# A change to a kernel

A Trainium2 kernel in Tile. Each change is traced through the code before it is run; then its result is given, and at the end why.

## The inputs

From the reference program:

~~~python
D_MODEL = 1024
BATCH = 1
SEQ = 256
DEPTH = 2
CHUNK = 64
Q_BLOCK = 128
ROPE_THETA = 10000.0
LN_EPS = 1e-5
RMS_EPS = 1e-6
DN_ALPHA = (2 * DEPTH) ** 0.25
DN_BETA = (8 * DEPTH) ** -0.25
N_MIXERS = 2
N_MLA = (DEPTH + 1) // 2
N_DSA = DEPTH // 2
MLA_HEADS = 8
MLA_NOPE = 128
MLA_ROPE = 64
MLA_V = 128
MLA_Q_RANK = 384
MLA_KV_RANK = 256
MLA_IN = MLA_Q_RANK + MLA_KV_RANK + MLA_ROPE
DSA_HEADS = 8
DSA_HEAD_DIM = D_MODEL // DSA_HEADS
IDX_HEADS = 8
IDX_DIM = 64
DSA_TOPK_MAX = 256
DSA_HD = DSA_HEADS * DSA_HEAD_DIM
DSA_IN = 3 * DSA_HD + IDX_HEADS * IDX_DIM + IDX_DIM + IDX_HEADS
PEER_HEADS = 8
PEER_NKEYS = 128
PEER_EXPERTS = PEER_NKEYS * PEER_NKEYS
PEER_QDIM = 256
PEER_TOPK = 16
PEER_TOK_BLOCK = 128
HEAD_DIM = 64
SB_HEADS = 8
MOBA_HEADS = 8
SB_WIDTH = SB_HEADS * HEAD_DIM
MOBA_WIDTH = MOBA_HEADS * HEAD_DIM
SB_Q_BLOCK = 128
MOBA_BLOCK = 256
MOBA_TOPK = 3
MOBA_Q_CHUNK = 128
ROPE_THETA_2 = 500000.0
ROPE_DIM = HEAD_DIM // 4
_drawn_inputs = setup_inputs
def setup_inputs(seed=0):
    out = dict(first_inputs(seed))
    for name, value in second_inputs(seed + 1).items():
        if name != "x":
            out[name + "_2"] = value
    return out
def setup_inputs(seed=0):
    import zlib
    import numpy as np
    out = dict(_drawn_inputs(seed))
    spreads = {}
    factors = {'mla_q_norm': 8.0, 'mla_kv_norm': 8.0}
    for name, (base, spread) in spreads.items():
        noise = np.random.default_rng([zlib.crc32(name.encode()), seed]).standard_normal(out[name].shape)
        drawn = base * np.exp(spread * noise) if base else spread * noise
        out[name] = __import__('jax').numpy.asarray(drawn.astype(out[name].dtype))
    for name, factor in factors.items():
        out[name] = (out[name] * factor).astype(out[name].dtype)
    return out
~~~

## The kernel

This version passes the check below. Parts that the changes do not touch are left out, as marked.

~~~python
import math
from contextlib import ExitStack, nullcontext
import numpy as np
import concourse.bass as bass
import concourse.tile as tile
from concourse import mybir
F32 = mybir.dt.float32
F32R = mybir.dt.float32r
BF = mybir.dt.bfloat16
F16 = mybir.dt.float16
U32 = mybir.dt.uint32
AF = mybir.ActivationFunctionType
# ... lines 13 to 16 left out
T = 256
# ... lines 18 to 24 left out
class Stream:
# ... lines 26 to 33 left out
        self.tc, self.nsplit, self.tail, self.pri = tc, nsplit, None, 0
    def _load(self, upto):
        while self.loads <= min(upto, len(self.plan) - 1):
            ap = self.plan[self.loads][1]
            r = self.raw.tile([128, 1024], F32, name="raw")
            self.last = self.nc.sync.dma_start(r[:, :ap.shape[-1]], ap)
            self.raws[self.loads] = r
            self.loads += 1
    def _split(self, upto):
        nc = self.nc
        while self.splits <= min(upto, len(self.plan) - 1):
# ... lines 45 to 49 left out
            with self.tc.high_priority(offset=self.pri):
                hi = pool.tile([128, 1024], F32R, name="whi")
                lo = pool.tile([128, 1024], F32R, name="wlo")
                nc.scalar.activation(hi[:, :w], r[:, :w], AF.Copy)
                eng = nc.gpsimd if self.plan[i][2] else nc.vector
                eng.tensor_tensor(lo[:, :w], r[:, :w], hi[:, :w].bitcast(F32), ALU.subtract)
            self.parts[i] = (hi, lo)
            self.splits += 1
            self._load(i + self.nraw)
    def group(self, keys):
# ... lines 60 to 63 left out
        return [self.parts.pop(i + j) for j in range(n)]
    def get(self, key):
# ... lines 66 to 69 left out
        return self.parts.pop(i)
FFN_OUT = {3: (0,), 4: (1, 2), 5: (3, 4), **{c: (c - 1,) for c in range(6, 19)}}
DOWN_ORDER = list(range(4, 128)) + list(range(4))
def make_plan(I, stages):
    plan = []
    def add(key, ap, pool=False, tail=False):
        plan.append((key, ap, pool, tail))
    for s in stages:
        if s == "mla":
            for k in range(8):
                add("mla_in", I["mla_in"][k], False, k > 4)
            for k in range(2):
                add("ukv_v", I["ukv_v"][k])
            add("uq_rope", I["uq_rope"][:, 0:1024])
            add("uq_rope", I["uq_rope"][:, 1024:1536])
# ... lines 85 to 95 stand in the diff
            l = int(s[4])
            for k in range(4):
                add("peer_q0", I["peer_q0"][l, k])
# ... lines 99 to 105 stand in the diff
            l = int(s[3])
            for nm in ("q_mb", "k_mb", "v_mb"):
                for k in range(4):
                    add(nm, I[nm][l, k])
            for nm in ("q_sb", "k_sb"):
                for k in range(4):
                    add(nm, I[nm][l, k])
            for k in range(4):
                add("v_sb", I["v_sb"][l, k])
            for k in range(16):
                add("gates", I["gates"][l, k])
            for k in range(8):
                add("branch", I["branch"][l, k])
            for k in range(8):
                add("w_out", I["w_out"][l, k], False, k > 3)
        elif s[:3] == "ffn":
            l = int(s[3])
            for k in range(4):
                add("ffn_in", I["ffn_in"][l, k])
            for c in range(2, 22):
                add("ffn_gate", I["ffn_gate"][l, c - 2])
                add("ffn_up", I["ffn_up"][l, c - 2])
                for k in FFN_OUT.get(c, ()):
                    add("ffn_down", I["ffn_down"][l, k])
            for c in range(18, 22):
                add("ffn_down", I["ffn_down"][l, c], False, True)
    return plan
class Build:
    def __init__(self, ctx, tc, I, out, stages):
        self.ctx, self.tc, self.nc, self.I, self.out = ctx, tc, tc.nc, I, out
        nc = tc.nc
        self.cst = ctx.enter_context(tc.tile_pool(name="cst", bufs=1))
        self.big = ctx.enter_context(tc.tile_pool(name="big", bufs=2))
        self.ps = ctx.enter_context(tc.tile_pool(name="ps", bufs=1, space=PSUM))
        self.dram = ctx.enter_context(tc.tile_pool(name="dram", bufs=1, space=DRAM))
        self.st = Stream(ctx, tc, make_plan(I, stages))
# ... lines 142 to 149 left out
        self.bg = []
    def acc(self):
        return self.ps.tile([128, 512], F32, name="acc", tag="acc", bufs=4)
    def acc4(self):
        return [[self.acc() for _ in range(2)] for _ in range(2)]
    def wk(self):
        return self.ps.tile([128, 512], F32, name="wk", tag="wk", bufs=4)
    def mmS(self, out, whi, wlo, xh, xl, nk, off=0):
        mm = self.nc.tensor.matmul
# ... lines 159 to 163 left out
    def mmM(self, outs, whi, wlo, xh, xl, cols, first, last):
        mm = self.nc.tensor.matmul
# ... lines 166 to 171 left out
    HALVES = [slice(0, 512), slice(512, 1024)]
    def proj(self, key, n, kk, cols, accs, xh, xl, each=None, head=1, tail=1):
        k, w = 0, len(cols) // kk
        while k < n:
            m = head if k == 0 else tail if k == n - tail else 1
            parts = self.st.group([key] * m)
            for a in range(2):
                outs = [accs[a][c][:, :cols[c].stop - cols[c].start] for c in range(w)]
                self.mmB([(hi, lo, xh[:, r, a * 128:a * 128 + 128], xl[:, r, a * 128:a * 128 + 128],
                           cols[j * w:j * w + w], r == 0, r == n * kk - 1)
                          for i, (hi, lo) in enumerate(parts) for j in range(kk) for r in ((k + i) * kk + j,)],
                         outs, k == 0 and head > 1)
            k += m
            if each:
                each()
    def mmB(self, jobs, outs, late):
        mm = self.nc.tensor.matmul
        if not late:
            for hi, lo, xh, xl, cols, first, last in jobs:
                if last:
                    for o, c in zip(outs, cols):
                        self.mmM([o], hi, lo, xh, xl, [c], first, last)
                else:
                    self.mmM(outs, hi, lo, xh, xl, cols, first, last)
            return
        for hi, lo, xh, xl, cols, first, last in jobs:
            for w, s in ((hi, first), (lo, False)):
                for o, c in zip(outs, cols):
                    mm(o, xh, w[:, c], start=s, stop=False)
        for hi, lo, xh, xl, cols, first, last in jobs:
            for o, c in zip(outs, cols):
                mm(o, xl, hi[:, c], start=False, stop=last)
    def split(self, pool, src, shape, nm, bufs=None):
# ... lines 205 to 207 left out
        nc.scalar.activation(hi, src, AF.Copy)
        nc.vector.tensor_tensor(lo, src, hi.bitcast(F32), ALU.subtract)
        return hi, lo
    def tick(self, n=1):
        for _ in range(n):
            while self.bg:
                try:
                    next(self.bg[0])
                    break
                except StopIteration:
                    self.bg.pop(0)
    def drain(self):
        while self.bg:
            self.tick()
    def new_xT(self):
        h = self.big.tile([128, 8, T], F32R, name="xTh", tag="big")
        l = self.big.tile([128, 8, T], F32R, name="xTl", tag="big")
        return h, l
    def load_res(self, pool):
# ... lines 227 to 244 stand in the diff
        for g in range(2):
            b = self.wk()
            for j in range(4):
                k = 4 * g + j
                nc.tensor.transpose(b[:, j * 128:j * 128 + 128], z[:, a, k * 128:k * 128 + 128], self.ident)
# ... lines 250 to 262 stand in the diff
        self.gb = self.lnp.tile([128, 2, D], F32, name="gb")
        with self.tc.issue_after(self.st.last.ins) if self.nln == 0 else nullcontext():
            for j in range(2):
                self.nc.sync.dma_start(self.gb[:, j], self.I["ln_rows"][self.nln, j:j + 1, :].to_broadcast([128, D]))
    def layernorm(self, accs, res):
        nc, ln, gb, p = self.nc, self.nln, self.gb, self.lnp
        self.nln += 1
        z = p.tile([128, 2, D], F32, name="z")
        if not self.last:
            self.xh, self.xl = self.new_xT()
        dst = None if self.last else self.dram.tile([T, D], F32, name=f"xd{ln}")
        for a in range(2):
            s6 = p.tile([128, 2, 6], F32, name="s6", bufs=2)
            mv = p.tile([128, 4], F32, name="mv", bufs=2)
            for h in range(2):
                c = self.HALVES[h]
                nc.vector.scalar_tensor_tensor(z[:, a, c], res[:, a, c], ALPHA, accs[a][h],
                                               op0=ALU.mult, op1=ALU.add)
                nc.vector.bn_stats(s6[:, h], z[:, a, c])
            nc.vector.bn_aggr(mv[:, 0:2], s6)
            nc.vector.tensor_scalar(mv[:, 2:3], mv[:, 1:2], 1e-5, None, op0=ALU.add)
            nc.gpsimd.tensor_tensor(mv[:, 3:4], mv[:, 2:3], self.mhalf, ALU.pow)
            for c in self.HALVES:
                nc.vector.scalar_tensor_tensor(z[:, a, c], z[:, a, c], mv[:, 0:1], gb[:, 0, c],
                                               op0=ALU.subtract, op1=ALU.mult)
            for c in self.HALVES:
                nc.vector.scalar_tensor_tensor(z[:, a, c], z[:, a, c], mv[:, 3:4], gb[:, 1, c],
                                               op0=ALU.mult, op1=ALU.add)
# ... lines 291 to 316 left out
    def tpose(self, dst, src, off, n):
        nc = self.nc
        for i in range(0, n, 2):
# ... lines 320 to 326 left out
            if (i // 2) % 2 == 0:
                nc.scalar.activation(o, b[:, :m * 256], AF.Copy)
            else:
                nc.vector.tensor_copy(o, b[:, :m * 256])
    def halves0(self, p, n, nm):
        e = [p.tile([128, n, T], F32, name=f"{nm}{j}") for j in range(2)]
# ... lines 333 to 335 left out
    def softmax(self, p, s, bias0, bias1, scale):
        nc = self.nc
        sm = p.tile([128, 8], F32, name="asm", bufs=3)
        P = p.tile([128, 384], F32, name="P", bufs=3)
        parts = ((bias0, 128, 0), (bias1, 256, 128))
        for j, (bias, w, o) in enumerate(parts):
            nc.vector.tensor_tensor_reduce(P[:, o:o + w], s[:, o:o + w], bias, 1.0, FLOOR, ALU.add, ALU.max, sm[:, j:j + 1])
        nc.vector.tensor_scalar(sm[:, 2:4], sm[:, 0:2], -scale, None, op0=ALU.mult)
        for j, (_, w, o) in enumerate(parts):
            nc.scalar.activation(P[:, o:o + w], P[:, o:o + w], AF.Exp, bias=sm[:, 2 + j:3 + j], scale=scale,
                                 accum_out=sm[:, 4 + j:5 + j])
        nc.vector.reciprocal(sm[:, 6:8], sm[:, 4:6])
        for j, (_, w, o) in enumerate(parts):
            nc.vector.tensor_scalar(P[:, o:o + w], P[:, o:o + w], sm[:, 6 + j:7 + j], None, op0=ALU.mult)
        return P
    def ptrans(self, p, P):
        nc = self.nc
        b = self.wk()
        for j in range(3):
            nc.tensor.transpose(b[:, j * 128:j * 128 + 128], P[:, j * 128:j * 128 + 128], self.ident)
        PT = p.tile([128, 384], F32, name="PT", bufs=2)
        nc.scalar.activation(PT, b[:, :384], AF.Copy)
        return PT
    def pv(self, PT, v, h, dv, out):
        mm = self.nc.tensor.matmul
# ... lines 361 to 370 stand in the diff
            PT[i - 1] = self.ptrans(p, P.pop(i - 1))
            if i in outs:
                self.outp(okey, [O.pop(outs[i])], outs[i], oa)
            o = self.wk()
            self.pv(PT.pop(i - 1), v, i - 1, 128, o[:, :256])
            O[i - 1] = self.split(op, o[:, :256], [128, 256], "oT")
        self.ln_begin()
        self.outp(okey, [O.pop(k) for k in range(4, 8)], 4, oa)
    def outp(self, key, ops, k, oa, n=8):
        parts = self.st.group([key] * len(ops))
        for a in range(2):
            t = slice(a * 128, a * 128 + 128)
            self.mmB([(hi, lo, oh[:, t], ol[:, t], self.HALVES, k + i == 0, k + i == n - 1)
                      for i, ((oh, ol), (hi, lo)) in enumerate(zip(ops, parts))], oa[a], False)
    def mla(self):
        nc, I, st, tc = self.nc, self.I, self.st, self.tc
        with ExitStack() as c0:
            res = self.load_res(c0.enter_context(tc.tile_pool(name="res", bufs=1)))
            st.tail = c0.enter_context(tc.tile_pool(name="tail", bufs=4, side="right"))
            c1 = ExitStack()
            p = c1.enter_context(tc.tile_pool(name="mla", bufs=1))
            mask = p.tile([128, 256], F32, name="cmask")
            nc.gpsimd.dma_start(mask, I["cmask"])
            cos = p.tile([128, 2, 64], F32, name="cos")
            sin = p.tile([128, 2, 64], F32, name="sin")
            nc.gpsimd.dma_start(cos, I["cos64"])
            nc.gpsimd.dma_start(sin, I["sin64"])
            gn = p.tile([128, 640], F32, name="gn")
# ... lines 399 to 405 stand in the diff
            junk = p.tile([128, 384], F32, name="junk", bufs=2)
            srcs = [(1, 384, 256), (0, 0, 384)]
            for a in range(2):
                sm = p.tile([128, 8], F32, name="rsm", bufs=2)
                for j, o, w in srcs:
                    nc.scalar.activation(junk[:, :w], accs[a][j][:, :w], AF.Square, accum_out=sm[:, j:j + 1])
                    nc.vector.tensor_scalar(sm[:, 2 + j:3 + j], sm[:, j:j + 1], 1.0 / w, 1e-6,
                                            op0=ALU.mult, op1=ALU.add)
                nc.gpsimd.tensor_tensor(sm[:, 4:6], sm[:, 2:4], self.mhalf.to_broadcast([128, 2]), ALU.pow)
                nc.vector.tensor_copy(h[:, a, 640:704], accs[a][1][:, 256:320])
                t = slice(a * 128, a * 128 + 128)
                for j, o, w in srcs:
                    nc.vector.scalar_tensor_tensor(h[:, a, o:o + w], accs[a][j][:, :w], sm[:, 4 + j:5 + j],
                                                   gn[:, o:o + w], op0=ALU.mult, op1=ALU.mult)
                for ks in ((3, 4), (0, 1, 2)):
                    b = self.wk()
                    for i, k in enumerate(ks):
                        nc.tensor.transpose(b[:, i * 128:i * 128 + 128], h[:, a, k * 128:k * 128 + 128], self.ident)
                    s = slice(ks[0], ks[-1] + 1)
                    bv = b[:, :len(ks) * 128].rearrange("p (k t) -> p k t", k=len(ks))
                    nc.scalar.activation(ch[:, s, t], bv, AF.Copy)
                    nc.vector.tensor_tensor(cl[:, s, t], bv, ch[:, s, t].bitcast(F32), ALU.subtract)
            va = self.acc4()
            qa = [[self.wk()] for _ in range(2)]
            def jobs(a, k0, ks, parts, cols, n):
                t = slice(a * 128, a * 128 + 128)
                return [(*w, ch[:, k, t], cl[:, k, t], c, k == k0, k == k0 + n - 1) for k, w, c in zip(ks, parts, cols)]
            v0, v1, r0 = st.group(["ukv_v", "ukv_v", "uq_rope"])
            for a in range(2):
                self.mmB(jobs(a, 3, (3, 4), (v0, v1), [self.HALVES] * 2, 2), va[a], True)
                self.mmB(jobs(a, 0, (0, 1), (r0, r0), [self.HALVES[:1], self.HALVES[1:]], 3), qa[a], True)
            r1 = st.get("uq_rope")
            for a in range(2):
                self.mmB(jobs(a, 0, (2,), (r1,), [self.HALVES[:1]], 3), qa[a], False)
            v = p.tile([128, 2, 1024], F32, name="v")
            for a in range(2):
                nc.scalar.activation(v[:, a, 0:512], va[a][0], AF.Copy)
                nc.vector.tensor_copy(v[:, a, 512:1024], va[a][1])
            qr = p.tile([128, 2, 512], F32, name="qr")
            for a in range(2):
                nc.scalar.activation(qr[:, a], qa[a][0], AF.Copy)
            kr = self.rope(p, h[:, :, 640:704], cos, sin, 1, 64, "kr")
            kr2 = p.tile([128, 2, 128], F32, name="kr2")
# ... lines 449 to 455 stand in the diff
                hi, lo = st.get("ukv_k")
                for j in range(4):
                    if j % 2 == 0:
                        b = self.wk()
                    self.mmS(b[:, (j % 2) * 256:(j % 2) * 256 + 256], hi, lo, ch[:, 3:5], cl[:, 3:5], 2, off=j * 256)
                    if j % 2:
                        nc.vector.tensor_copy(knT[:, 4 * g + j - 1:4 * g + j + 1, :].rearrange("p a t -> p (a t)"), b)
            def qnope(g):
                hi, lo = st.get("uq_nope")
                b = self.wk()
                for j in range(2):
                    self.mmS(b[:, j * 256:j * 256 + 256], hi, lo, ch, cl, 3, off=j * 384)
                nc.scalar.activation(qnT[:, 2 * g:2 * g + 2, :].rearrange("p a t -> p (a t)"), b, AF.Copy)
            def score(hd):
                b = self.wk()
                for a in range(2):
                    w = 128 * (a + 1)
                    s = b[:, a * 128:a * 128 + w]
                    q = slice(a * 128, a * 128 + 128)
                    nc.tensor.matmul(s, qnT[:, hd, q], knT[:, hd, :w], start=True, stop=False)
                    nc.tensor.matmul(s, qrT[:, hd // 2, q], krT[hd % 2][:, 0, :w], start=False, stop=True)
                return b
            knope(0)
            qnope(0)
            b = self.wk()
            for a in range(2):
                nc.tensor.transpose(b[:, a * 128:a * 128 + 128], kr2[:, a], self.ident)
            for j in range(2):
                nc.scalar.activation(krT[j][j * 64:j * 64 + 64, 0, :], b[j * 64:j * 64 + 64, :256], AF.Copy)
# ... lines 485 to 493 stand in the diff
    def dsa(self):
        nc, I, st, tc = self.nc, self.I, self.st, self.tc
        with ExitStack() as c0:
            res = self.load_res(c0.enter_context(tc.tile_pool(name="res", bufs=1)))
# ... lines 498 to 503 stand in the diff
            for w in (64, 128):
                for nm in ("cos", "sin"):
# ... lines 506 to 517 stand in the diff
            kT = p.tile([128, 8, T], F32, name="kT")
            def index(q):
                wi = q.tile([128, 2, 8], F32, name="wi")
                nc.vector.tensor_scalar(wi, hx[:, :, 576:584], (8 ** -0.5) * (64 ** -0.5), None, op0=ALU.mult)
                ki = self.rope(q, hx[:, :, 512:576], tb["cos", 64], tb["sin", 64], 1, 64, "ki")
                k2 = q.tile([128, 2, 128], F32, name="k2")
                for j in range(2):
                    nc.vector.tensor_copy(k2[:, :, j * 64:j * 64 + 64], ki)
                qi = self.rope(q, hx[:, :, 0:512], tb["cos", 64], tb["sin", 64], 8, 64, "qi")
                yield
                yield
                b = self.wk()
                for a in range(2):
                    nc.tensor.transpose(b[:, a * 128:a * 128 + 128], k2[:, a], self.ident)
                for j in range(2):
                    nc.scalar.activation(kiT[j][j * 64:j * 64 + 64, 0, :], b[j * 64:j * 64 + 64, :256], AF.Copy)
                yield
                qiT = q.tile([128, 4, T], F32, name="qiT")
                self.tpose(qiT, qi, 0, 4)
                yield
                sc = q.tile([128, 384], F32, name="sc")
                for hd in range(8):
                    b = self.wk()
# ... lines 541 to 546 left out
                    for a in range(2):
                        c = slice(a * 128, a * 128 + 128 * (a + 1))
                        if hd == 0:
                            nc.vector.tensor_scalar(sc[:, c], r[:, c], wi[:, a, hd:hd + 1], None, op0=ALU.mult)
                        else:
                            nc.vector.scalar_tensor_tensor(sc[:, c], r[:, c], wi[:, a, hd:hd + 1], sc[:, c],
                                                           op0=ALU.mult, op1=ALU.add)
                    yield
                for a in range(2):
                    c = slice(a * 128, a * 128 + 128 * (a + 1))
                    m = mask[:, 128:256] if a == 0 else mask
                    nc.vector.tensor_tensor(sc[:, c], sc[:, c], m, ALU.add)
                for r in range(8):
                    for a in range(2):
                        c = slice(a * 128, a * 128 + 128 * (a + 1))
                        m8 = q.tile([128, 8], F32, name="m8", bufs=4)
                        nc.vector.max(m8, sc[:, c])
                        nc.vector.match_replace(sc[:, c], m8, sc[:, c], FLOOR)
                    yield
                for a in range(2):
                    c = slice(a * 128, a * 128 + 128 * (a + 1))
                    nc.vector.tensor_scalar(bias[a], sc[:, c], -2e38, NEG, op0=ALU.is_gt, op1=ALU.mult)
                yield
            def rotate(q, src, dst):
                for hf in range(2):
# ... lines 572 to 578 stand in the diff
                b = self.wk()
                for a in range(2):
                    w = 128 * (a + 1)
                    nc.tensor.matmul(b[:, a * 128:a * 128 + w], qT[:, hd, a * 128:a * 128 + 128], kT[:, hd, :w],
# ... lines 583 to 621 stand in the diff
        nc, I, st, tc = self.nc, self.I, self.st, self.tc
        st.pri = PRI
        with ExitStack() as c0:
            sp = c0.enter_context(tc.tile_pool(name="pstage", bufs=1))
            AD = self.dram.tile([64, 128, 512], F32, name=f"AD{l}")
            IG = sp.tile([128, 4, T], F16, name="IG")
            c1 = ExitStack()
            rp = c1.enter_context(tc.tile_pool(name="proute", bufs=1))
            V = [rp.tile([128, 2, 8, 16], F32, name=f"V{a}") for a in range(2)]
            X = [rp.tile([128, 2, 8, 16], U32, name=f"X{a}") for a in range(2)]
            P16 = [rp.tile([128, 8, 16], U32, name=f"P{a}") for a in range(2)]
# ... lines 633 to 640 left out
            def pair(hd, ss):
                for a in range(2):
                    for side in range(2):
                        topk16(rp, V[a][:, side, hd], X[a][:, side, hd], ss[:, side, a, :], 128)
                    yield
                for a in range(2):
                    cd = rp.tile([128, 16, 16], F32, name="cand", bufs=2)
                    nc.vector.tensor_tensor(cd, V[a][:, 0, hd, :, None].to_broadcast([128, 16, 16]),
                                            V[a][:, 1, hd, None, :].to_broadcast([128, 16, 16]), ALU.add)
                    topk16(rp, best[:, a, hd], P16[a][:, hd], cd.rearrange("p a b -> p (a b)"), 256)
                    yield
            def to_hk(src, j, a):
                b = self.wk()
# ... lines 654 to 662 left out
            def select():
                e = rp.tile([128, 16, 16], F32, name="ge")
                gs = rp.tile([128, 2, 16], F32, name="gs")
                bv = best.rearrange("p a h k -> p (a h) k")
# ... lines 667 to 715 left out
            ac = [[self.acc()] for _ in range(2)]
# ... lines 717 to 739 left out
            def gates():
# ... lines 741 to 745 left out
                for t0 in range(0, T, TB):
# ... lines 747 to 754 left out
                    for q in range(TB // 4):
# ... lines 756 to 761 left out
                        bv = b.rearrange("p (t i) -> p i t", t=4)
# ... lines 763 to 792 left out
            oa = self.acc4()
# ... lines 794 to 805 left out
            for k in range(125):
                m = 4 if k == 124 else 1
                while len(ops) < m + 2 and k + len(ops) < 128:
                    ops.append(act(k + len(ops)))
                if k + 2 == 64:
                    gc.close()
                    st.tail = c0.enter_context(tc.tile_pool(name="tail", bufs=4))
                    res = self.load_res(c0.enter_context(tc.tile_pool(name="res", bufs=1)))
                    self.ln_begin()
                self.outp("peer_up", ops[:m], k, oa, n=128)
                ops = ops[m:]
                fetch(k + 8)
            st.pri = 0
            self.layernorm(oa, res)
    def mix(self, l):
        nc, I, st, tc = self.nc, self.I, self.st, self.tc
        with ExitStack() as c0:
            res = self.load_res(c0.enter_context(tc.tile_pool(name="res", bufs=1)))
            st.tail = c0.enter_context(tc.tile_pool(name="tail", bufs=4, side="right"))
            c1 = ExitStack()
            p = c1.enter_context(tc.tile_pool(name="mixo", bufs=1))
            oT = [[p.tile([128, 4, T], F32R, name=f"o{j}{x}") for x in "hl"] for j in range(2)]
            sig = p.tile([128, 16, T], F32, name="sig")
            c2 = ExitStack()
            p = c2.enter_context(tc.tile_pool(name="mix", bufs=1))
# ... lines 831 to 833 left out
            nc.sync.dma_start(smf, I["smask"])
            smask = p.tile([128, 128], BF, name="smask")
            nc.vector.tensor_copy(smask, smf)
            idb = p.tile([128, 128], BF, name="idb")
            nc.vector.tensor_copy(idb, self.ident)
            tri = p.tile([128, 2, 128], F32, name="tri")
            nc.sync.dma_start(tri, I["tri"])
            cos = p.tile([128, 2, 16], F32, name="cos")
# ... lines 842 to 848 stand in the diff
                ac = [[self.acc()] for _ in range(2)]
                self.proj(nm, 4, 2, self.HALVES, ac, self.xh, self.xl, each=lambda: self.tick(ticks), head=head)
                nc.scalar.activation(t_[:, 0], ac[0][0], AF.Copy)
                nc.vector.tensor_copy(t_[:, 1], ac[1][0])
                return t_
            def proj_S(nm, put, ticks):
                for c in range(4):
                    if c % 2 == 0:
                        b = self.acc()
                    hi, lo = st.get(nm)
                    self.mmS(b[:, (c % 2) * 256:(c % 2) * 256 + 256], hi, lo, self.xh, self.xl, 8)
                    if c % 2:
                        put(c - 1, b)
                    self.tick(ticks)
            def put_halves(e, c, b):
                for j in range(2):
                    r = slice(j * 64, j * 64 + 64)
                    o = e[j][r, c:c + 2, :].rearrange("p a t -> p (a t)")
                    if j == 0:
                        nc.scalar.activation(o, b[r, :], AF.Copy)
                    else:
                        nc.vector.tensor_copy(o, b[r, :])
            def prope(x):
# ... lines 872 to 874 left out
                for a in range(2):
# ... lines 876 to 880 left out
                    nc.vector.tensor_tensor(v[:, a, :, 0:16], t1[:, a], t2[:, a], ALU.add)
# ... lines 882 to 884 left out
            def moba():
                qT = p.tile([128, 4, T], F32, name="mqT")
                self.tpose(qT, q_mb, 0, 4)
                yield
                for i in range(0, 4, 2):
                    b = self.wk()
# ... lines 891 to 895 left out
                yield
                P, PT = {}, {}
                for i in range(10):
                    if i < 8:
                        b = self.wk()
# ... lines 901 to 904 left out
                        P[i] = self.softmax(p, b, cmask[:, 128:256], cmask, 0.125)
                    if 1 <= i < 9:
                        PT[i - 1] = self.ptrans(p, P.pop(i - 1))
                    yield
                    if 2 <= i:
                        h = i - 2
                        if h % 2 == 0:
                            o = self.wk()
                        self.pv(PT.pop(h), v_mb, h, 64, o[(h % 2) * 64:(h % 2) * 64 + 64, :256])
                        if h % 2:
                            put_o(1, h // 2, o)
                    yield
            def stick():
                mm = nc.tensor.matmul
                S, Z, W = {}, {}, {}
# ... lines 920 to 945 stand in the diff
                        if h % 2 == 0:
                            o = self.wk()
                        self.pv(W.pop(h), v_sb, h, 64, o[(h % 2) * 64:(h % 2) * 64 + 64, :256])
                        if h % 2:
                            put_o(0, h // 2, o)
                    yield
            self.bg = []
            q_mb = proj_M("q_mb", 0, 3)
# ... lines 954 to 957 left out
            self.bg.append(moba())
            q_sb = p.tile([128, 4, T], F32, name="q_sb")
            proj_S("q_sb", lambda c, b: nc.scalar.activation(q_sb[:, c:c + 2, :].rearrange("p a t -> p (a t)"), b,
                                                             AF.Copy, scale=0.125), 2)
            proj_S("k_sb", lambda c, b: put_halves(kz["ksb"], c, b), 2)
            v_sb = proj_M("v_sb", 2)
            self.bg.append(stick())
            for c in range(16):
                if c % 2 == 0:
                    b = self.acc()
                hi, lo = st.get("gates")
                self.mmS(b[:, (c % 2) * 256:(c % 2) * 256 + 256], hi, lo, self.xh, self.xl, 8)
                if c % 2:
                    nc.scalar.activation(sig[:, c - 1:c + 1, :].rearrange("p a t -> p (a t)"), b, AF.Copy)
                self.tick(2)
            self.drain()
            c2.close()
            for j in range(4):
                nc.scalar.activation(sig[:, j::4, :], sig[:, j::4, :], AF.Sigmoid)
            oa = self.acc4()
            mg = []
            mp = c0.enter_context(tc.tile_pool(name="mixg", bufs=1, side="right"))
# ... lines 980 to 995 left out
    def ffn(self, l):
        nc, I, st, tc = self.nc, self.I, self.st, self.tc
        with ExitStack() as c0:
            p = c0.enter_context(tc.tile_pool(name="ffn", bufs=2))
            res = self.load_res(p)
            st.tail = c0.enter_context(tc.tile_pool(name="tail", bufs=4, side="right"))
            hs = []
            ac = [[self.acc()] for _ in range(2)]
            self.proj("ffn_in", 4, 2, self.HALVES, ac, self.xh, self.xl, head=3)
            h0 = p.tile([128, 2, 256], F32, name="h0")
            s0 = p.tile([128, 2, 256], F32, name="s0")
            for a in range(2):
                nc.scalar.activation(s0[:, a], ac[a][0][:, 0:256], AF.Silu)
                nc.vector.tensor_tensor(h0[:, a], ac[a][0][:, 256:512], s0[:, a], ALU.mult)
            oa = self.acc4()
            for c in range(2, 22):
                b = self.wk()
                for j, nm in enumerate(("ffn_gate", "ffn_up")):
                    self.mmS(b[:, j * 256:j * 256 + 256], *st.get(nm), self.xh, self.xl, 8)
                if c == 2:
                    bt = self.wk()
# ... lines 1017 to 1020 left out
                    for j in range(2):
                        hs.append(self.split(p, bt[:, j * 256:j * 256 + 256], [128, T], "hf", bufs=5))
                s = p.tile([128, T], F32, name="silu")
                nc.scalar.activation(s, b[:, 0:256], AF.Silu)
                h = p.tile([128, T], F32, name="hf")
                nc.vector.tensor_tensor(h, b[:, 256:512], s, ALU.mult)
                hs.append(self.split(p, h, [128, T], "hf", bufs=5))
                for k in FFN_OUT.get(c, ()):
                    self.outp("ffn_down", [hs.pop(0)], k, oa, n=22)
            self.ln_begin()
            self.outp("ffn_down", hs, 18, oa, n=22)
# ... lines 1032 to 1044 stand in the diff
def prepare(inp):
    A = {}
    f = lambda n: np.ascontiguousarray(inp[n], dtype=inp[n].dtype)
    cc = np.ascontiguousarray
    def S(w):
        k, n = w.shape
        return w.reshape(k // 128, 128, n // 128, 128).transpose(2, 1, 0, 3).reshape(n // 128, 128, k)
    def M(w):
        return w.reshape(w.shape[0] // 128, 128, w.shape[1])
# ... lines 1054 to 1057 left out
    A["xT"] = cc(inp["x"][0].T.reshape(8, 128, T).transpose(1, 0, 2))
    A["mla_in"] = cc(M(inp["mla_w_in"][0]))
    uq, ukv = inp["mla_w_uq"][0], inp["mla_w_ukv"][0]
    A["uq_rope"] = cc(uq[:, :, 128:].reshape(3, 128, 512).transpose(1, 0, 2).reshape(128, 1536))
    A["uq_nope"] = cc(S(uq[:, :, :128].reshape(384, 1024)).reshape(4, 2, 128, 384).transpose(0, 2, 1, 3).reshape(4, 128, 768))
    A["ukv_k"] = cc(S(ukv[:, :, :128].reshape(256, 1024)).reshape(2, 4, 128, 256).transpose(0, 2, 1, 3).reshape(2, 128, 1024))
    A["ukv_v"] = cc(M(ukv[:, :, 128:].reshape(256, 1024)))
    A["mla_o"] = cc(M(inp["mla_w_o"][0]))
    A["mla_norm"] = cc(np.concatenate([inp["mla_q_norm"][0], inp["mla_kv_norm"][0]])[None])
    w = inp["dsa_w_in"][0]
    A["dsa_idx"] = cc(M(w[:, 3072:]))
    A["dsa_qkv"] = cc(np.stack([M512(w[:, c * 512:c * 512 + 512]) for c in range(6)]))
    A["dsa_o"] = cc(M(inp["dsa_w_o"][0]))
    A["peer_q0"] = cc(np.stack([M512(inp["peer_w_q"][l][:, :512]) for l in range(2)]))
    A["peer_q"] = cc(np.stack([S(inp["peer_w_q"][l][:, 512:]) for l in range(2)]))
    A["peer_keys"] = cc(inp["peer_sub_keys"].transpose(0, 4, 2, 1, 3))
    A["peer_down"] = cc(inp["peer_w_down"].reshape(2, 128, 128, 8, 128).transpose(0, 1, 4, 3, 2).reshape(2, 128, 128, 1024))
# ... lines 1075 to 1107 left out
    tri = np.zeros((128, 2, 128), np.float32)
# ... lines 1109 to 1118 left out
def body(tc, I, out, stages=STAGES):
    with ExitStack() as ctx:
        Build(ctx, tc, I, out, stages).run(stages)
def kernel(**inputs):
# ... lines 1123 to 1126 left out
    I = {k: nc.dram_tensor(f"in_{k}", v.shape, mybir.dt.from_np(v.dtype), kind="ExternalInput").ap()
# ... lines 1128 to 1133 left out
~~~

## The check

Each version is built for the chip and then run in the instruction-level simulator with its race detector on. The run must end, and the outputs must be finite and agree with the reference within bounds. A version can fail by a data race, a semaphore race, a deadlock, NaN or inf, wrong values, a read of memory that it has not written, or a refusal by the build. The simulator fills memory that was never written with NaN and refuses most reads of bytes that still belong to an earlier tile. Tile gives a tile its slot at its first write; tiles of one tag take their slots in the order in which the code first writes them, while other ready work may be reordered; a deadlock over slots is found when the kernel is built.

## Change 1, to the kernel above

~~~diff
--- before.py
+++ after.py
@@ -85,11 +85,11 @@
             for key, i in MLA_ORDER:
                 add(key, I[key][i], False, key == "mla_o" and i > 3)
         elif s == "dsa":
-            for k in range(8):
-                add("dsa_idx", I["dsa_idx"][k])
             for c in range(6):
                 for k in range(4):
                     add("dsa_qkv", I["dsa_qkv"][c, k])
+                for k in range(8 if c == 0 else 0):
+                    add("dsa_idx", I["dsa_idx"][k])
             for k in range(8):
                 add("dsa_o", I["dsa_o"][k], False, k > 3)
         elif s[:4] == "peer":
@@ -99,7 +99,7 @@
             for k in range(12):
                 add("peer_q", I["peer_q"][l, k])
             for i, k in enumerate(DOWN_ORDER):
-                add("peer_down", I["peer_down"][l, k], i % 4 == 3)
+                add("peer_down", I["peer_down"][l, k], i % (2 if i < 40 else 4) == 1)
             for k in range(128):
                 add("peer_up", I["peer_up"][l, k], False, k > 123)
         elif s[:3] == "mix":
@@ -227,18 +227,20 @@
         r = pool.tile([128, 2, D], F32, name="xres")
         self.nc.gpsimd.dma_start(r, self.xd.rearrange("(a p) d -> p a d", p=128))
         return r
-    def start_x(self):
-        nc = self.nc
-        with self.tc.tile_pool(name="x0", bufs=1) as p:
-            f = p.tile([128, 8, T], F32, name="x0")
-            self.xh, self.xl = self.new_xT()
-            for k in range(0, 8, 2):
-                nc.sync.dma_start(f[:, k:k + 2], self.I["xT"][:, k:k + 2])
-                self.st._load(k // 2)
-            for k in range(8):
-                nc.scalar.activation(self.xh[:, k], f[:, k], AF.Copy)
-                nc.vector.tensor_tensor(self.xl[:, k], f[:, k], self.xh[:, k].bitcast(F32), ALU.subtract)
+    def start_x(self, n):
+        f = self.x0c.enter_context(self.tc.tile_pool(name="x0", bufs=1)).tile([128, 8, T], F32, name="x0")
+        self.xh, self.xl = self.new_xT()
+        self.x0 = f
+        for k in range(0, 8, 2):
+            self.nc.sync.dma_start(f[:, k:k + 2], self.I["xT"][:, k:k + 2])
+            self.st._load(k // 2)
+        for k in range(n):
+            self.xsplit(k)
         self.xd = self.I["x"]
+    def xsplit(self, k):
+        h = self.xh[:, k]
+        self.last_act = self.nc.scalar.activation(h, self.x0[:, k], AF.Copy)
+        self.nc.vector.tensor_tensor(self.xl[:, k], self.x0[:, k], h.bitcast(F32), ALU.subtract)
     def to_T(self, p, z, a):
         nc = self.nc
         t = slice(a * 128, a * 128 + 128)
@@ -250,13 +252,16 @@
             s = slice(4 * g, 4 * g + 4)
             bv = b.rearrange("p (k t) -> p k t", k=4)
             h, l = self.xh[:, s, t], self.xl[:, s, t]
-            nc.scalar.activation(h, bv, AF.Copy)
+            self.last_act = nc.scalar.activation(h, bv, AF.Copy)
             if a == 0:
                 f = p.tile([128, 4, 128], F32, name="fT", bufs=2)
                 nc.scalar.activation(f, bv, AF.Copy)
                 nc.gpsimd.tensor_tensor(l, f, h.bitcast(F32), ALU.subtract)
             else:
                 nc.vector.tensor_tensor(l, bv, h.bitcast(F32), ALU.subtract)
+    def exp_table(self):
+        with self.tc.issue_after(self.last_act.ins):
+            self.nc.scalar.preload_act_table_set("natural_log_exp_and_others")
     def ln_begin(self):
         self.lnc = ExitStack()
         self.lnp = self.lnc.enter_context(self.tc.tile_pool(name="ln", bufs=1, side="right"))
@@ -361,10 +366,10 @@
         c = slice(h * dv, h * dv + dv)
         mm(out, v[:, 0, c], PT[:, 0:256], start=True, stop=False)
         mm(out[:, 128:256], v[:, 1, c], PT[:, 256:384], start=False, stop=True)
-    def attend(self, p, op, first, score, bias0, bias1, scale, v, okey, oa, outs, extra={}):
-        P, PT, O = {0: first}, {}, {}
+    def attend(self, p, op, P, score, bias0, bias1, scale, v, okey, oa, outs, extra={}):
+        PT, O = {}, {}
         for i in range(1, 9):
-            if i < 8:
+            if i < 8 and i not in P:
                 P[i] = self.softmax(p, score(i), bias0, bias1, scale)
             if i in extra:
                 extra[i]()
@@ -399,7 +404,11 @@
             nc.gpsimd.dma_start(gn, I["mla_norm"].to_broadcast([128, 640]))
             krT = self.halves0(p, 1, "krT")
             accs = self.acc4()
-            self.proj("mla_in", 8, 1, [slice(0, 384), slice(384, 704)], accs, self.xh, self.xl, tail=3)
+            nx = iter(((2,), (3, 4), (5,), (6, 7)))
+            def each():
+                for k in next(nx, ()):
+                    self.xsplit(k)
+            self.proj("mla_in", 8, 1, [slice(0, 384), slice(384, 704)], accs, self.xh, self.xl, each=each, tail=3)
             h = p.tile([128, 2, 704], F32, name="h")
             ch = p.tile([128, 5, T], F32R, name="ch")
             cl = p.tile([128, 5, T], F32R, name="cl")
@@ -449,7 +458,7 @@
             for j in range(2):
                 nc.vector.tensor_copy(kr2[:, :, j * 64:j * 64 + 64], kr)
             qr = self.rope(p, qr, cos, sin, 8, 64, "qrr")
-            knT = p.tile([128, 8, T], F32, name="knT")
+            knT = self.x0
             qnT = p.tile([128, 8, T], F32, name="qnT")
             qrT = p.tile([128, 4, T], F32, name="qrT")
             def knope(g):
@@ -485,9 +494,9 @@
             self.tpose(qrT, qr, 0, 4)
             oa = self.acc4()
             with tc.tile_pool(name="mlao", bufs=5) as op:
-                first = self.softmax(p, score(0), mask[:, 128:256], mask, 192 ** -0.5)
+                P = {0: self.softmax(p, score(0), mask[:, 128:256], mask, 192 ** -0.5)}
                 qnope(1)
-                self.attend(p, op, first, score, mask[:, 128:256], mask, 192 ** -0.5, v, "mla_o", oa, {3: 0, 5: 1, 6: 2, 7: 3},
+                self.attend(p, op, P, score, mask[:, 128:256], mask, 192 ** -0.5, v, "mla_o", oa, {3: 0, 5: 1, 6: 2, 7: 3},
                             {1: lambda: knope(1), 2: lambda: qnope(2), 4: lambda: qnope(3)})
             c1.close()
             self.layernorm(oa, res)
@@ -498,6 +507,7 @@
             st.tail = c0.enter_context(tc.tile_pool(name="tail", bufs=4, side="right"))
             c1 = ExitStack()
             p = c1.enter_context(tc.tile_pool(name="dsa", bufs=1))
+            self.exp_table()
             mask = p.tile([128, 256], F32, name="cmask")
             nc.sync.dma_start(mask, I["cmask"])
             tb = {}
@@ -506,12 +516,7 @@
                     tb[nm, w] = p.tile([128, 2, w], F32, name=f"{nm}{w}")
                     nc.sync.dma_start(tb[nm, w], I[f"{nm}{w}"])
             kiT = self.halves0(p, 1, "kiT")
-            accs = self.acc4()
-            self.proj("dsa_idx", 8, 1, [slice(0, 292), slice(292, 584)], accs, self.xh, self.xl, head=3)
             hx = p.tile([128, 2, 584], F32, name="hx")
-            for a in range(2):
-                nc.scalar.activation(hx[:, a, 0:292], accs[a][0][:, :292], AF.Copy)
-                nc.vector.tensor_copy(hx[:, a, 292:584], accs[a][1][:, :292])
             bias = [p.tile([128, 128], F32, name="bias0"), p.tile([128, 256], F32, name="bias1")]
             qkv = [p.tile([128, 2, 1024], F32, name=f"qkv{j}") for j in range(3)]
             qT = p.tile([128, 8, T], F32, name="qT")
@@ -572,7 +577,6 @@
                     c = slice(hf * 512, hf * 512 + 512)
                     r = self.rope(q, src[:, :, c], tb["cos", 128], tb["sin", 128], 4, 128, "rr")
                     yield
-                    yield
                     self.tpose(dst[:, 4 * hf:4 * hf + 4], r, 0, 4)
                     yield
             def score(hd):
@@ -583,39 +587,46 @@
                                      start=True, stop=True)
                 return b
             def begin():
-                first.append(self.softmax(p, score(0), bias[0], bias[1], 128 ** -0.5))
-                yield
-            first = []
+                for i in range(2):
+                    P[i] = self.softmax(p, score(i), bias[0], bias[1], 128 ** -0.5)
+                    yield
+            P = {}
             with tc.tile_pool(name="drope", bufs=2) as qr, tc.tile_pool(name="didx", bufs=1) as qi:
-                self.bg = [index(qi)]
+                self.bg = []
                 more = iter([])
                 for c in range(6):
                     ac = [[self.acc()] for _ in range(2)]
                     def each():
-                        self.tick()
-                        if next(more, 1) and c == 5 and not first and not self.bg:
+                        self.tick(2 if c < 4 else 1)
+                        if next(more, 1) and c == 5 and not P and not self.bg:
                             self.bg = [begin()]
-                    self.proj("dsa_qkv", 4, 2, self.HALVES, ac, self.xh, self.xl, each=each)
+                    self.proj("dsa_qkv", 4, 2, self.HALVES, ac, self.xh, self.xl, each=each, head=3 if c == 0 else 1)
                     for a in range(2):
                         o = qkv[c // 2][:, a, (c % 2) * 512:(c % 2) * 512 + 512]
                         if a == 0:
                             nc.scalar.activation(o, ac[a][0], AF.Copy)
                         else:
                             nc.vector.tensor_copy(o, ac[a][0])
+                    if c == 0:
+                        accs = self.acc4()
+                        self.proj("dsa_idx", 8, 1, [slice(0, 292), slice(292, 584)], accs, self.xh, self.xl)
+                        for a in range(2):
+                            nc.scalar.activation(hx[:, a, 0:292], accs[a][0][:, :292], AF.Copy)
+                            nc.vector.tensor_copy(hx[:, a, 292:584], accs[a][1][:, :292])
+                        self.bg = [index(qi)]
                     if c in (1, 3):
                         for _ in more:
                             pass
                         more = rotate(qr, qkv[c // 2], (qT, kT)[c // 2])
                 for _ in more:
                     pass
+                if not P:
+                    self.bg.append(begin())
                 self.drain()
-                if not first:
-                    for _ in begin():
-                        pass
             v = qkv[2]
             oa = self.acc4()
             with tc.tile_pool(name="dsao", bufs=5) as op:
-                self.attend(p, op, first[0], score, bias[0], bias[1], 128 ** -0.5, v, "dsa_o", oa, {2: 0, 4: 1, 5: 2, 7: 3})
+                self.attend(p, op, P, score, bias[0], bias[1], 128 ** -0.5, v, "dsa_o", oa, {2: 0, 4: 1, 5: 2, 7: 3})
             c1.close()
             self.layernorm(oa, res)
     def peer(self, l):
@@ -842,7 +853,7 @@
             sin = p.tile([128, 2, 16], F32, name="sin")
             nc.sync.dma_start(cos, I["cos16"])
             nc.sync.dma_start(sin, I["sin16"])
-            nc.scalar.preload_act_table_set("natural_log_exp_and_others")
+            self.exp_table()
             kz = {n: self.halves0(p, 4, n) for n in ("kmb", "ksb")}
             def proj_M(nm, ticks, head=1):
                 t_ = p.tile([128, 2, 512], F32, name=nm)
@@ -920,26 +931,29 @@
                 for i in range(10):
                     if i < 8:
                         kk, q = kz["ksb"][i % 2], q_sb
-                        z, z2 = self.wk(), self.wk()
-                        for t, end in ((z, True), (z2, False)):
-                            mm(t[:, 0:256], kk[:, i // 2, 0:128], q[:, i // 2, :], start=True, stop=False)
-                            mm(t[:, 256:384], kk[:, i // 2, 128:256], q[:, i // 2, 128:256], start=False, stop=False)
-                            mm(t[:, 0:128], idb, smask, start=False, stop=False)
-                            mm(t[:, 256:384], idb, smask, start=False, stop=end)
+                        z = self.wk()
+                        mm(z[:, 0:256], kk[:, i // 2, 0:128], q[:, i // 2, :], start=True, stop=False)
+                        mm(z[:, 256:384], kk[:, i // 2, 128:256], q[:, i // 2, 128:256], start=False, stop=False)
+                        mm(z[:, 0:128], idb, smask, start=False, stop=False)
+                        mm(z[:, 256:384], idb, smask, start=False, stop=True)
                         e = p.tile([128, 384], F32, name="sbe", bufs=2)
                         nc.scalar.activation(e, z[:, :384], AF.Abs)
                         nc.scalar.activation(e, e, AF.Exp, scale=-1.0)
                         nc.scalar.activation(e, e, AF.Ln, bias=1.0)
                         s = p.tile([128, 384], F32, name="sbs", bufs=2)
                         nc.vector.scalar_tensor_tensor(s, z[:, :384], 0.0, e, op0=ALU.max, op1=ALU.add)
-                        S[i], Z[i] = s, z2
+                        zc = p.tile([128, 384], F32, name="sbz", bufs=2)
+                        nc.scalar.activation(zc, z[:, :384], AF.Copy)
+                        S[i], Z[i] = s, zc
                     yield
                     if 1 <= i < 9:
-                        s, z2 = S.pop(i - 1), Z.pop(i - 1)
-                        mm(z2[:, :384], tri[:, 0], s, start=False, stop=False)
-                        mm(z2[:, 128:256], tri[:, 1], s[:, 256:384], start=False, stop=True)
+                        s, z = S.pop(i - 1), Z.pop(i - 1)
+                        c = self.wk()
+                        mm(c[:, :384], tri[:, 0], s, start=True, stop=False)
+                        mm(c[:, 128:256], tri[:, 1], s[:, 256:384], start=False, stop=True)
                         w = p.tile([128, 384], F32, name="sbw", bufs=3)
-                        nc.scalar.activation(w, z2[:, :384], AF.Exp)
+                        nc.vector.tensor_tensor(w, c[:, :384], z, ALU.add)
+                        nc.scalar.activation(w, w, AF.Exp)
                         W[i - 1] = w
                     if 2 <= i:
                         h = i - 2
@@ -1032,13 +1046,15 @@
             self.layernorm(oa, res)
     def run(self, stages):
         self.nln = STAGES.index(stages[0])
-        self.start_x()
+        self.x0c = ExitStack()
+        self.start_x(2 if stages[0] == "mla" else 8)
         for i, s in enumerate(stages):
             self.last = i == len(stages) - 1
             if s in ("mla", "dsa"):
                 getattr(self, s)()
             else:
                 getattr(self, s[:-1])(int(s[-1]))
+            self.x0c.close()
 MLA_ORDER = [("ukv_k", 0), ("uq_nope", 0), ("uq_nope", 1), ("ukv_k", 1), ("uq_nope", 2), ("mla_o", 0), ("uq_nope", 3)]
 MLA_ORDER += [("mla_o", i) for i in range(1, 8)]
 STAGES = ["mla", "peer0", "dsa", "peer1", "mix0", "ffn0", "mix1", "ffn1"]
~~~

### Trace

1. Hunks in diff order.
 - Plan: `dsa_idx` (8 entries) moves behind the four `dsa_qkv` entries of c=0. The `peer_down` Pool flag becomes `i % (2 if i < 40 else 4) == 1`.
 - `start_x(n)`/`xsplit`: the `x0` tile lives on in `self.x0`, its pool in `x0c`. `to_T` records `last_act`.
 - `exp_table`: a table preload behind `last_act`, called in dsa and mix.
 - `attend` takes a dict `P`.
 - mla: splits run inside `proj` through `each`; `knT = self.x0`.
 - dsa: `accs`/`hx` move into the loop, `rotate` loses a yield, `begin` makes two softmaxes, tick counts change.
 - stick: one `wk` for z, a new SBUF tag `sbz`, a second `wk` for c, and Exp in place on w.
 - `run`: `x0c` is opened, and closed after each stage.

2. Plan against consumers in dsa. The c=0 `proj` takes four `dsa_qkv`, grouped 3 and 1. Then `proj("dsa_idx", 8, ...)` takes eight one by one, then c=1..5 take four each, then `dsa_o`. The plan gives 4 qkv, 8 idx, 20 qkv, 8 o, which is the same order. The largest head group is still three tiles, as it was for `dsa_idx`. The internals of `group` are left out, but the demand on it is no larger.

3. Does the head=3 form work with kk=2? w = 2//2 = 1 and outs holds one bank. Job r uses `cols[j*w:j*w+w]`, one half. In `mmB` late, r=0 hi has start=True and r=1..5 hi/lo accumulate. The second loop adds xl·hi with last False. The k=3 group covers r=6,7 and r=7 stops. There is one start per bank, so `has_written` is cleared once and every later write adds.

4. `peer_down` flag. For i<40 the odd ones go to Pool, afterwards i%4==1. The instruction is `eng.tensor_tensor(lo, r, hi...)`, all in SBUF, and Pool already ran it for other i. No PSUM operand reaches Pool. Only load balance changes.

5. mla_in: is any xh block read before it is split? n=8, head=1, tail=3 gives k=0,1,2,3,4 singly, then m=3 at k=5. `start_x(2)` split 0 and 1. After k=0 comes split 2; after k=1, 3 and 4; after k=2, 5; after k=3, 6 and 7. Readers: k=1 reads block 1, k=2 reads 2, k=3 reads 3, k=4 reads 4, k=5 reads 5,6,7. Each split stands in the code before its reader. The fifth and sixth `each` calls hit `next(nx, ())`, which gives an empty tuple. All four DMAs of `x0` (a pair of blocks each) precede in `start_x`.

6. `knT = self.x0`. Both are [128, 8, 256] F32, 8 KiB per partition. The first write, `nc.vector.tensor_copy(knT[...])` in `knope(0)`, comes after the last `xsplit` read by ScalarE and VectorE. It is the same tile object, so tracked WAR edges supply the waits. Heads 0..3 are written by knope(0). knope(1) sits in extra at i=1 and writes 4..7, before score(4) at i=4. No head is read holding x data.

7. Pool nesting and space. `x0c` opens before `res`, `tail`, `mla` and closes after the `with` of mla has ended, so the order is LIFO. In mla, x0's 8 KiB replaces knT's 8 KiB, so the peak is equal. During layernorm the mla pool is gone and x0 stays. Later `x0c.close()` calls act on an empty stack.

8. `exp_table`. `last_act` is set by `xsplit` at the start and by `to_T` in each layernorm with a transposed output, so it exists at dsa, mix0 and mix1. The edge runs backwards to an already traced ScalarE instruction on the same queue, so it makes no cycle. The preload call existed in mix, and `.ins` is already used on a DMA result. Early loading cannot alter values, provided other sets are loaded before their own uses; the Trainium skill (ScalarE: Activation LUTs) says a compiler pass puts a load before each activation needing one.

9. dsa PSUM acc slots. c=0 takes two, then `acc4` takes four: two free, two waiting for the copies of `ac`. Those copies are written before the idx matmuls and depend only on earlier matmuls. Afterwards `hx` is filled by ScalarE and VectorE, and c=1 reuses slots. No cycle.

10. Does `index(qi)` run before `hx` exists? In c=0, `self.bg = []` and `tick(2)` falls through `while self.bg`. bg becomes `[index(qi)]` only after both hx copies. hx columns 0..583 are all written, 0:292 and 292:584.

11. Does index finish before `begin`? Yields: 2+1+1+8+8+1 = 21, so the 22nd tick ends it. c=1,2,3 give 4·2 = 8 ticks each, 24 in all. It is over within c=3, and `bias` is complete.

12. `rotate` now has 4 yields. The qT one starts after c=1 and ends in c=3's first `each`. The kT one is created after c=3: c=4 makes four next calls, and the first `each` of c=5 gets 1. With P empty and bg empty, begin is queued there. The next three ticks run softmax 0, softmax 1 and the end. P is non-empty at `if not P`, so no double begin occurs. qT and kT are both complete by then.

13. `attend` with P={0,1}. i=1 skips the softmax and pops 0. i=2 makes P[2] and pops 1, and so on; i=8 pops 7. Live P tiles are at most two, with bufs=3. mla starts with {0} and behaves as before.

14. stick, PSUM. Slots per iteration are z_i, c_{i-1}, and o on even h. o stays live across the next z and c, three of four `wk` slots. z is freed by the copy to `zc`, c by the add. `tick` works only on bg[0], so moba and stick do not interleave.

15. stick, bank conflict? ScalarE's `zc` Copy and VectorE's `scalar_tensor_tensor` both read z with no data edge. The Trainium skill's PSUM page makes even read against read a collision. Both name the same PSUM tile, and the framework's bank tracker serialises two engines on one bank within a tensor. That closes it.

16. stick, values. The old z2 = masked z + tri·s. Now c's first matmul has start=True on 0:384 and the second adds at 128:256. `tensor_tensor(w, c, z, ADD)` has one PSUM and one SBUF input, which is legal. The Exp argument is the same up to fp32 rounding order. Local `c` shadows nothing that stick reads elsewhere.

17. `sbz`, bufs=2: zc_{i+1} is written before zc_i is read, two live; zc_{i+2} waits only for the add of iteration i+1. It costs 3072 bytes more in the mix pool. The stream pool sizes are left out, so the total cannot be formed.

18. Weighing: no step found a failure. The riskiest new access is `knT = self.x0`, closed by all eight `xsplit` calls standing before `knope(0)` on one tracked tile. Next is the two-engine read of z, closed by bank tracking. The remaining doubt is the unformed mix space. The forecast is a pass.

Verdict before the run: it passes the check (chance of passing: 88 in 100).

### Result

The version passed the check.

## Why change 1 passed

A near version read memory that it had not written, or went out of bounds:

~~~text
RuntimeError: Attempt to read data for sbuf tensor xTh_82 (id: 10) accessed memory that's uninitialized
~~~

From that version to this one:

~~~diff
--- before.py
+++ after.py
@@ -239,8 +239,7 @@
         self.xd = self.I["x"]
     def xsplit(self, k):
-        if k < 8:
-            h = self.xh[:, k]
-            self.last_act = self.nc.scalar.activation(h, self.x0[:, k], AF.Copy)
-            self.nc.vector.tensor_tensor(self.xl[:, k], self.x0[:, k], h.bitcast(F32), ALU.subtract)
+        h = self.xh[:, k]
+        self.last_act = self.nc.scalar.activation(h, self.x0[:, k], AF.Copy)
+        self.nc.vector.tensor_tensor(self.xl[:, k], self.x0[:, k], h.bitcast(F32), ALU.subtract)
     def to_T(self, p, z, a):
         nc = self.nc
@@ -406,7 +405,8 @@
             krT = self.halves0(p, 1, "krT")
             accs = self.acc4()
-            nx = iter(range(2, 8))
+            nx = iter(((2,), (3, 4), (5,), (6, 7)))
             def each():
-                self.xsplit(next(nx, 8))
+                for k in next(nx, ()):
+                    self.xsplit(k)
             self.proj("mla_in", 8, 1, [slice(0, 384), slice(384, 704)], accs, self.xh, self.xl, each=each, tail=3)
             h = p.tile([128, 2, 704], F32, name="h")
~~~

The easiest place to break was the xT split, now spread through the `mla_in` projection. `proj` with n=8 and `tail=3` runs groups at k=0,1,2,3,4 and then one group of three at k=5, calling `each` after every group. The last group reads blocks 5, 6 and 7, and only five calls come before it.

In the near version `iter(range(2, 8))` gave one block per call: 2, 3, 4, 5, 6. Block 7 was split only in the sixth call, after the group that reads it. The message names `xTh`, the tensor behind `self.xh`. It does not print the block; by this count it is likely block 7.

This version's `iter(((2,), (3, 4), (5,), (6, 7)))` finishes all splits in four calls, so every writer stands in the code before its reader. The rule comes from the check as stated and from the message: a matmul's read of unwritten bytes, as here, is refused. Dependencies follow code order, so a later split cannot feed an earlier matmul.

The other new use of that data, `knT = self.x0`, first writes in `knope(0)`. That is after every `xsplit` read, on the same tracked tile.

On a chip. No chip run of this version is shown, and a pass in the simulator leaves that open.

The trace in hindsight. The forecast was right. Step 5 decided it: it lists the groups, the `each` calls and the readers 5, 6, 7, which is the count the near version fails. 

The pass settles for the simulator the doubts on the reuse of `x0`, the `begin` timing, the two readers of z, and the mix space that step 17 could not total. Steps 2 and 17 rested partly on left-out lines, the body of `group` and the stream pool sizes. Step 8 assumes that the left-out layernorm lines call `to_T`.

To carry over. When producer steps are moved into a callback of a grouped loop, count the callbacks that run before each group and check that every block the group reads is written by then, above all where the last group takes several blocks at once.
